# A change to a kernel

A Trainium2 kernel in Tile for eight cores. Each change is traced through the code before it is run; then its result is given, and at the end why.

## The inputs

From the reference program:

~~~python
D_MODEL = 2048
BATCH = 1
SEQ = 1024
DEPTH = 1
ATTN_HEAD_DIM = 64
ATTN_WIDTH = D_MODEL // 2
ATTN_HEADS = ATTN_WIDTH // ATTN_HEAD_DIM
ATTN_KV_HEADS = ATTN_HEADS // 4
ATTN_GROUP = ATTN_HEADS // ATTN_KV_HEADS
ATTN_KV_COLS = ATTN_KV_HEADS * ATTN_HEAD_DIM
WINDOW = 128
BLOCK = 128
HALO = -(-WINDOW // BLOCK)
N_BUCKETS = 32
MAX_DISTANCE = 128
RET_WIDTH = D_MODEL - ATTN_WIDTH
RET_HEADS = 8
RET_VAL_DIM = RET_WIDTH // RET_HEADS
RET_KEY_DIM = RET_VAL_DIM // 2
RET_QK_COLS = RET_HEADS * RET_KEY_DIM
CHUNK = 128
ROPE_BASE = 10000.0
MIX_WIDTH = ATTN_WIDTH + RET_WIDTH
SPLIT_SIZES = (ATTN_WIDTH, ATTN_KV_COLS, ATTN_KV_COLS, ATTN_WIDTH,
               RET_QK_COLS, RET_QK_COLS, RET_WIDTH, RET_WIDTH)
IN_WIDTH = sum(SPLIT_SIZES)
EPS = 1e-6
kernel_name = 'hymba_swa_retention_block'
_drawn_inputs = setup_float32
def setup_float32(seed: int = 0) -> dict:
    key = jax.random.key(0)
    ks = jax.random.split(key, 12)
    f32 = jnp.float32
    x = jax.random.normal(ks[0], (BATCH, SEQ, D_MODEL), f32)
    norm_w = 1.0 + 0.02 * jax.random.normal(ks[1], (DEPTH, D_MODEL), f32)
    w_in = jax.random.normal(ks[2], (DEPTH, D_MODEL, IN_WIDTH), f32) * D_MODEL ** -0.5
    attn_sink = 0.5 * jax.random.normal(ks[3], (DEPTH, ATTN_HEADS), f32)
    rel_bias = 0.1 * jax.random.normal(ks[4], (N_BUCKETS, ATTN_HEADS), f32)
    attn_out_norm_w = 1.0 + 0.02 * jax.random.normal(ks[5], (DEPTH, ATTN_WIDTH), f32)
    scales = jnp.log(2.0 ** (5.0 + jnp.arange(RET_HEADS, dtype=f32)) - 1.0)
    ret_decay_fwd = scales[None] + 0.05 * jax.random.normal(ks[6], (DEPTH, RET_HEADS), f32)
    ret_decay_bwd = scales[None] + 0.05 * jax.random.normal(ks[7], (DEPTH, RET_HEADS), f32)
    ret_gn_w = 1.0 + 0.02 * jax.random.normal(ks[8], (DEPTH, RET_WIDTH), f32)
    w_out = jax.random.normal(ks[9], (DEPTH, MIX_WIDTH, D_MODEL), f32) * MIX_WIDTH ** -0.5
    final_norm_w = 1.0 + 0.02 * jax.random.normal(ks[10], (D_MODEL,), f32)
    return {'x': x, 'norm_w': norm_w, 'w_in': w_in, 'attn_sink': attn_sink,
            'rel_bias': rel_bias, 'attn_out_norm_w': attn_out_norm_w,
            'ret_decay_fwd': ret_decay_fwd, 'ret_decay_bwd': ret_decay_bwd,
            'ret_gn_w': ret_gn_w, 'w_out': w_out, 'final_norm_w': final_norm_w}
def setup_float32(seed=0):
    import zlib
    import numpy as np
    out = dict(_drawn_inputs(seed))
    spreads = {}
    factors = {'attn_sink': 8.0, 'attn_out_norm_w': 7.398, 'ret_gn_w': 8.0, 'final_norm_w': 2.863}
    for name, (base, spread) in spreads.items():
        noise = np.random.default_rng([zlib.crc32(name.encode()), seed]).standard_normal(out[name].shape)
        drawn = base * np.exp(spread * noise) if base else spread * noise
        out[name] = __import__('jax').numpy.asarray(drawn.astype(out[name].dtype))
    for name, factor in factors.items():
        out[name] = (out[name] * factor).astype(out[name].dtype)
    return out
def setup_inputs():
    return {k: jnp.asarray(v).astype(jnp.bfloat16) for k, v in setup_float32(0).items()}
~~~

## The kernel

This version passes the check below. Parts that the changes do not touch are left out, as marked.

~~~python
import math
import ml_dtypes
import numpy as np
from concourse import bass, mybir
from concourse.kernels.custom_comms.operand import DstId, remote_transfer
from concourse.libnrt import (
    PhysicalAddress,
    get_dma_mask_from_physical,
    logical_to_physical_core_id as l2p,
)
F32 = mybir.dt.float32
BF = mybir.dt.bfloat16
ALU = mybir.AluOpType
ACTF = mybir.ActivationFunctionType
POOL = mybir.EngineType.Pool
GROUPS = [list(range(8))]
EPS = 1e-6
# ... lines 18 to 84 left out
def kernel(tc, ins, outs):
# ... lines 86 to 89 left out
    t_rope = nc.inline_tensor(_rope_table(), name="tab_rope")
    t_core = nc.inline_tensor(_core_table(), name="tab_core")
    pid_s = nc.sync.partition_id()
    pid_a = nc.scalar.partition_id()
    g_s, g_a = pid_s % 4, pid_a % 4
# ... lines 95 to 99 left out
    ):
        xo = K.tile([128, 4, 512], BF, name="xo")
        xs = ins["x"][:]
        cbf = K.tile([128, 768], BF, name="cbf")
        cf = K.tile([128, 276], F32, name="cf")
        rope = K.tile([128, 4, 2, 64], F32, name="rope")
        lrm = K.tile([128, 2], F32, name="lrm")
        nwb = K.tile([128, 4], BF, name="nwb")
# ... lines 108 to 111 left out
        wo = K.tile([128, 16, 512], BF, name="wo")
# ... lines 113 to 115 left out
        dec = K.tile([128, 4], BF, name="dec")
        rb = K.tile([33, 4], BF, name="rb")
        w_in = ins["w_in"][:][0]
        win_w = w_in.rearrange("(j i p) c -> i p j c", j=4, i=4, p=128)
        win_k = w_in.rearrange("(k p) c -> p k c", p=128)
        w0v = w0[:, :, 0:512].rearrange("p (j i) c -> i p j c", i=4)
        def cols(base, width, gg):
            return bass.ds(gg * width + base, width)
        def bcast(ap, n, parts):
            return bass.AP(tensor=ap.tensor, offset=ap.offset, ap=[[0, parts], [1, n]])
# ... lines 126 to 151 stand in the diff
        stin = K.tile([128, 4, 4], F32, name="stin")
        kT = K.tile([128, 2, 768], BF, name="kT")
        vh = K.tile([128, 2, 64], BF, name="vh")
        E = K.tile([128, 2, 128], F32, name="E")
        AG = [K.tile([128, 4, 257], F32, name=f"AG{c}") for c in range(4)]
        xTf = K.tile([128, 4, 257], F32, name="xTf")
        xTo = xTf[:].bitcast(BF)
        nc.gpsimd.memset(xTf[:, :, 256:257], 0.0)
        FT = [xTf[:]] + [K.tile([128, 4, 257], F32, name=f"FT{c}")[:] for c in range(1, 4)]
        FT += [w0f[:, 4 * c:4 * c + 4, :] for c in range(4)]
# ... lines 162 to 169 left out
        def arms(fn):
            for arm in tc.SwitchCoreId([POOL]):
                base = arm.logical - arm.logical % 8
                fn(arm, base, arm.logical % 8)
        def dst_of(arm, base, r):
            return PhysicalAddress.from_phys(l2p(base + r, arm.node_id_4))
        def group_send(cc, sends, local=None):
            def f(arm, base, me):
                half, g = me // 4, me % 4
                for sem, dst, src in sends:
                    ts = []
                    for j in range(4):
                        pa = dst_of(arm, base, half * 4 + j)
                        ts.append(remote_transfer(
                            dst_ids=[DstId(rid=pa.rid, pnc=pa.pnc)], dma_engine_mask=0xF << (4 * j),
                            remote_sem=sem.sem, src=src, dst=dst(g)))
                    cc.remote_dma_fused(ts, local_sem=local)
                if local is not None:
# ... lines 188 to 194 stand in the diff
            junk = K.tile([128, 512], BF, name="junk")
            for i in range(4):
                pt = PS.tile([128, 4, 128], BF, name=f"xt{i}", tag=("s", "s", "tr", "tr")[i], bufs=2)
                for c in range(4):
                    nc.tensor.transpose(pt[:, c, :], xo[:, c, i * 128:(i + 1) * 128], ident)
                nc.vector.tensor_scalar(out=xTo[:, i, 0:512], in0=pt[:].rearrange("p c t -> p (c t)"),
                                        scalar1=nw[:, i:i + 1], scalar2=None, op0=ALU.mult)
            for c in range(4):
                nc.vector.tensor_tensor_reduce(out=junk[:], in0=xo[:, c, :], in1=xo[:, c, :], scale=1.0, scalar=0.0,
                                               op0=ALU.mult, op1=ALU.add, accum_out=ss[:, c:c + 1])
            with tc.collective(replica_groups=GROUPS, sems=8,
                               shared_outs=[t[:] for t in xT] + [stin[:], kT[:], vh[:], E[:]]) as cc:
                sends = [(cc.sems[i], lambda g, i=i: xT[i][:, g, :], xTo[:, i, 0:512]) for i in range(4)]
                sends.append((cc.sems[4], lambda g: stin[:, g, :], ss[:]))
                group_send(cc, sends, local=cc.sems[7])
                for i in range(4):
# ... lines 211 to 217 stand in the diff
                            nc.tensor.matmul(p0[c][:], lhsT=xT[i][:, j, c * 128:(c + 1) * 128], rhs=w0[:, 4 * j + i, 0:512],
                                             start=(i == 0 and j == 0), stop=(i == 3 and j == 3))
# ... lines 220 to 231 stand in the diff
                nc.sync.dma_start(out=w1[:, :, 256:384], in_=win_k[:, :, cols(2560, 128, g_s)])
                nc.sync.dma_start(out=lrm[:], in_=t_core[:][bass.ds(pid_s * 128, 128), :])
                nc.sync.dma_start(out=snk[:], in_=bcast(ins["attn_sink"][:], 4, 128))
                nc.sync.dma_start(out=w2[:, :, 0:256], in_=win_k[:, :, cols(1536, 256, g_s)])
                nc.sync.dma_start(out=w2[:, :, 256:512], in_=win_k[:, :, cols(4608, 256, g_s)])
                nc.sync.dma_start(out=par[:, 0:256], in_=bcast(ins["attn_out_norm_w"][:], 256, 128))
                nc.sync.dma_start(out=par[:, 256:512], in_=bcast(ins["ret_gn_w"][:], 256, 128))
                nc.sync.dma_start(out=fnw[:], in_=bcast(ins["final_norm_w"][:], 512, 128))
                nc.sync.dma_start(out=wo[:], in_=ins["w_out"][:][0].rearrange("(k p) c -> p k c", p=128))
# ... lines 241 to 244 left out
                nc.vector.tensor_scalar(out=rl[:], in0=dec[:], scalar1=-1.0, scalar2=0.0, op0=ALU.mult, op1=ALU.max)
                nc.vector.tensor_scalar(out=ab[:], in0=dec[:], scalar1=0.0, scalar2=None, op0=ALU.max)
                nc.vector.tensor_tensor(out=ab[:], in0=ab[:], in1=rl[:], op=ALU.add)
                nc.scalar.activation(out=ab[:], in_=ab[:], func=ACTF.Exp, scale=-1.0)
                nc.scalar.activation(out=ab[:], in_=ab[:], func=ACTF.Ln, bias=1.0)
                nc.vector.tensor_tensor(out=lg[:, 0:4], in0=ab[:], in1=rl[:], op=ALU.add)
                nc.vector.tensor_scalar(out=lg[:, 0:4], in0=lg[:, 0:4], scalar1=-1.0, scalar2=None, op0=ALU.mult)
                lgv = lg[:, 0:4].rearrange("p (h d) -> d p h", d=2)
                nc.vector.tensor_scalar(out=lg[:, 4:6], in0=lgv[0], scalar1=cf[:, 270:271], scalar2=None, op0=ALU.mult)
                nc.vector.scalar_tensor_tensor(out=lg[:, 4:6], in0=lgv[1], scalar=cf[:, 271:272], in1=lg[:, 4:6],
                                               op0=ALU.mult, op1=ALU.add)
                dk = K.tile([128, 8], F32, name="dk")
                nc.vector.tensor_tensor(out=dk[:, 0:4], in0=cf[:, 256:260], in1=lg[:, 0:4], op=ALU.mult)
                nc.vector.tensor_tensor(out=dk[:, 4:8], in0=cf[:, 260:264], in1=lg[:, 0:4], op=ALU.mult)
                nc.scalar.activation(out=dk[:], in_=dk[:], func=ACTF.Exp)
                ce = K.tile([128, 2, 5], F32, name="ce")
# ... lines 261 to 264 left out
                DT = K.tile([128, 2, 128], F32, name="DT")
                for h in range(2):
                    nc.vector.tensor_scalar(out=DT[:, h, :], in0=cf[:, 128:256], scalar1=lg[:, 2 * h + 1:2 * h + 2],
                                            scalar2=None, op0=ALU.mult)
                    nc.vector.scalar_tensor_tensor(out=DT[:, h, :], in0=cf[:, 0:128], scalar=lg[:, 2 * h:2 * h + 1],
                                                   in1=DT[:, h, :], op0=ALU.mult, op1=ALU.add)
                nc.scalar.activation(out=DT[:], in_=DT[:], func=ACTF.Exp)
                sink = K.tile([128, 4], F32, name="sink")
                nc.vector.tensor_copy(sink[:], snk[:])
                g0(2, range(4))
                bias = K.tile([128, 4, 384], BF, name="bias")
                biasL = K.tile([128, 4, 384], BF, name="biasL")
                biasR = K.tile([128, 4, 384], BF, name="biasR")
                for h in range(4):
                    pb = PS.tile([128, 384], F32, name="pb", tag="s", bufs=2)
                    nc.tensor.matmul(pb[:], lhsT=flip, rhs=brev[:, h, :], start=True, stop=True)
                    nc.scalar.copy(bias[:, h, :], pb[:])
                nc.gpsimd.tensor_copy(biasL[:, :, 128:384], bias[:, :, 128:384])
                nc.gpsimd.tensor_copy(biasR[:, :, 0:256], bias[:, :, 0:256])
                nc.vector.tensor_scalar(out=biasL[:, :, 0:128], in0=bias[:, :, 0:128], scalar1=lrm[:, 0:1],
                                        scalar2=None, op0=ALU.add)
                nc.vector.tensor_scalar(out=biasR[:, :, 256:384], in0=bias[:, :, 256:384], scalar1=lrm[:, 1:2],
                                        scalar2=None, op0=ALU.add)
                rst = K.tile([128, 4], F32, name="rst")
                rst8 = K.tile([128, 4], F32, name="rst8")
                rsth = K.tile([128, 4], F32, name="rsth")
                mh = cf[:, 269:270]
                nc.vector.tensor_reduce(out=rst[:], in_=stin[:].rearrange("p s c -> p c s"),
                                        axis=mybir.AxisListType.X, op=ALU.add)
                nc.vector.tensor_scalar(out=rst[:], in0=rst[:], scalar1=1.0 / 2048, scalar2=EPS, op0=ALU.mult, op1=ALU.add)
# ... lines 295 to 300 stand in the diff
                T = K.tile([128, 2, 128], F32, name="T")
                KV = K.tile([128, 4, 2, 128], F32, name="KV")
                nc.vector.memset(L[0:64, 0], 0.0)
                nc.vector.memset(L[64:128, 3], 0.0)
                def rope_op(ps, sc, c, nm, n=2):
                    t1 = W.tile([128, 2, 64], F32, name="t1" + nm)
                    t2 = W.tile([128, 2, 64], F32, name="t2" + nm)
                    r = W.tile([128, 2, 64], BF, name="r" + nm, bufs=n)
                    v = ps.rearrange("p (h e) -> p h e", h=2)
                    for t, s in ((t1, 0), (t2, 1)):
                        nc.vector.scalar_tensor_tensor(
                            out=t[:], in0=v, scalar=sc, in1=rope[:, c, s, :].unsqueeze(1).to_broadcast([128, 2, 64]),
                            op0=ALU.mult, op1=ALU.mult)
                    nc.vector.tensor_tensor(
                        out=r[:].rearrange("p h (i s) -> p (h i) s", s=2), in0=t1[:].rearrange("p h (i s) -> p (h i) s", s=2),
                        in1=t2[:].rearrange("p h (i s) -> p (h i) s", s=2)[:, :, ::-1], op=ALU.add)
                    return r
                def decay_op(r, d, nm, n=2):
                    o = W.tile([128, 2, 2, 64], BF, name=nm, bufs=n)
                    for h in range(2):
                        nc.gpsimd.tensor_tensor(
                            out=o[:, h], in0=r[:, h, :].unsqueeze(1).to_broadcast([128, 2, 64]),
                            in1=d[:, 2 * h:2 * h + 2].unsqueeze(2).to_broadcast([128, 2, 64]), op=ALU.mult)
                    return o
                kds = {}
                def kpost(c):
                    ps = p0[c]
                    s1 = rst[:, c:c + 1]
                    kr = rope_op(ps[:, 0:128], rst8[:, c:c + 1], c, "k", 4)
                    nc.scalar.activation(out=vav[:, c, :], in_=ps[:, 192:512], func=ACTF.Copy, scale=s1)
                    kk = W.tile([128, 2, 64], BF, name="kk", bufs=4)
                    nc.scalar.activation(out=kk[:], in_=ps[:, 128:192].unsqueeze(1).to_broadcast([128, 2, 64]),
                                         func=ACTF.Copy, scale=s1)
                    kds[c] = kk, kr, decay_op(kr, dk[:, 0:4], "kd", 4)
                def kt(c):
                    kk, kr, kd = kds[c]
                    tr = PS.tile([128, 2, 128], BF, name="ktr", tag="tr", bufs=2)
                    nc.tensor.transpose(tr[:, 0, :], kk[:].rearrange("p a b -> p (a b)"), ident)
                    nc.tensor.transpose(tr[:, 1, :], kr[:].rearrange("p a b -> p (a b)"), ident)
                    nc.scalar.copy(kT[:, :, (c + 1) * 128:(c + 2) * 128], tr[:])
                def kv(c):
                    kd = kds[c][2]
                    kv = PS.tile([128, 2, 128], F32, name="kv", tag="r", bufs=1)
                    for h in range(2):
# ... lines 345 to 360 stand in the diff
                    if part == 0:
                        G[c]["p1"] = PS.tile([128, 384], F32, name="p1", tag="mm", bufs=2)
# ... lines 363 to 369 stand in the diff
                        qr = rope_op(ps[:, 256:384], rst[:, c:c + 1], c, "q")
                        qd = decay_op(qr, dk[:, 4:8], "qd")
                        G[c]["q"] = qa, qr, qd
                def qt(c):
                    qa, qr, qd = G[c]["q"]
                    tr = PS.tile([128, 5, 128], BF, name="qtr", tag="tr", bufs=2)
# ... lines 376 to 381 stand in the diff
                    nc.vector.tensor_copy(qz[64:128, :, 1, :], tr[64:128, 0:3, :])
                    nc.scalar.copy(qdT[:], tr[:, 3:5, :])
                def g2mm(c, part):
                    if part == 0:
                        G[c]["p2"] = PS.tile([128, 512], F32, name="p2", tag="mm", bufs=2)
                    ps = G[c]["p2"]
# ... lines 388 to 394 stand in the diff
                        nc.scalar.activation(out=th[:], in_=ps[:], func=ACTF.Tanh, scale=sc)
                        nc.vector.scalar_tensor_tensor(out=gs[:], in0=ps[:], scalar=sc, in1=par[:], op0=ALU.mult, op1=ALU.mult)
                        nc.vector.scalar_tensor_tensor(out=gs[:], in0=th[:], scalar=1.0, in1=gs[:], op0=ALU.add, op1=ALU.mult)
# ... lines 398 to 429 stand in the diff
                        g["o"] = PS.tile([128, 4, 64], F32, name="ao", tag="o", bufs=1)
                    o = g["o"]
                    for e in range(2):
                        for b in range(3):
                            blk = c + b - 1
# ... lines 435 to 452 stand in the diff
                                                       in1=L[:, c, h, :], op0=ALU.mult, op1=ALU.add)
                def rs_(c):
                    g = G[c]
                    S = PS.tile([128, 2, 128], F32, name="Sr", tag="r", bufs=1)
# ... lines 457 to 463 stand in the diff
                    for h in range(2):
# ... lines 465 to 509 stand in the diff
                    kw = dict(pid=pa.pnc, routing_id=pa.rid, dma_engine_mask=m)
                    if me < 4:
                        cc.remote_dma(kT[:, 0, 0:128], kT[:, 0, 512:640], remote_sem=cc.sems[5], **kw)
                        cc.remote_dma(vh[:, 0, :], vav[:, 3, 0:64], remote_sem=cc.sems[5], **kw)
                        cc.remote_dma(E[0:64], T[0:64], remote_sem=cc.sems[6], **kw)
                    else:
                        cc.remote_dma(kT[:, 0, 640:768], kT[:, 0, 128:256], remote_sem=cc.sems[5], **kw)
                        cc.remote_dma(vh[:, 1, :], vav[:, 0, 0:64], remote_sem=cc.sems[5], **kw)
                        cc.remote_dma(E[64:128], T[64:128], remote_sem=cc.sems[6], **kw)
# ... lines 519 to 548 stand in the diff
                fsend(c, pf)
            def final(b):
                f = FT[b]
                sa = W.tile([128, 1], F32, name="sf")
                st = W.tile([128, 4], F32, name="stf")
                nc.vector.tensor_tensor_reduce(out=st[:], in0=f[:, :, 256:257].rearrange("p s o -> p (s o)"), in1=cf[:, 272:276],
                                               scale=1.0, scalar=EPS, op0=ALU.mult, op1=ALU.add, accum_out=sa[:])
                nc.gpsimd.tensor_tensor(out=sa[:], in0=sa[:], in1=mh, op=ALU.pow)
                fo = W.tile([128, 4, 512], BF, name="fo")
                for h in range(2):
                    nc.vector.tensor_scalar(out=fo[:, 2 * h:2 * h + 2, :], in0=f[:, 2 * h:2 * h + 2, 0:256].bitcast(BF), scalar1=sa[:],
                                            scalar2=None, op0=ALU.mult)
# ... lines 561 to 563 left out
            with tc.collective(replica_groups=GROUPS, sems=12,
                               shared_outs=[t[:] for t in AG] + FT) as c2:
                def fsend(c, pf):
                    def f(arm, base, me):
                        b = (me // 4) * 4 + c
                        pa = dst_of(arm, base, 0)
                        m = get_dma_mask_from_physical(l2p(base + me, arm.node_id_4), l2p(base, arm.node_id_4)) if me else 0xFFFF
                        c2.remote_dma(FT[b][:, me % 4, :], pf[:], remote_sem=c2.sems[4 + b], pid=pa.pnc,
                                      routing_id=pa.rid, dma_engine_mask=m)
                        if me == 0:
                            tot = [16, 0]
                            for r in range(1, 8):
                                m = get_dma_mask_from_physical(l2p(base + r, arm.node_id_4), l2p(base, arm.node_id_4))
                                tot[r // 4] += bin(m).count("1")
                            c2.wait_inc(c2.sems[4 + c], tot[0], acquire=[FT[c]])
                            c2.wait_inc(c2.sems[8 + c], tot[1], acquire=[FT[4 + c]])
                    arms(f)
                def send(c):
                    group_send(c2, [(c2.sems[c], lambda g: AG[c][:, g, :], G[c]["pay"][:])])
                    c2.wait_inc(c2.sems[c], 16, acquire=[AG[c][:]])
# ... lines 584 to 656 stand in the diff
                final(7)
~~~

## The check

Each version is built for the chip and then run in the instruction-level simulator with its race detector on. The run must end, and the outputs must be finite and agree with the reference within bounds. A version can fail by a data race, a semaphore race, a deadlock, NaN or inf, wrong values, a read of memory that it has not written, or a refusal by the build. The simulator fills memory that was never written with NaN and refuses most reads of bytes that still belong to an earlier tile. Tile gives a tile its slot at its first write; tiles of one tag take their slots in the order in which the code first writes them, while other ready work may be reordered; a deadlock over slots is found when the kernel is built.

## Change 1, to the kernel above

~~~diff
--- before.py
+++ after.py
@@ -126,26 +126,24 @@
         def xload(eng, c):
             eng.dma_start(out=xo[:, c, :], in_=xs[0, c * 128:(c + 1) * 128, :])
         def w0load(i):
-            for base, width, o in ((3072, 128, 0), (1024, 64, 128), (1280, 64, 192), (3584, 256, 256)):
-                nc.sync.dma_start(out=w0v[i][:, :, o:o + width], in_=win_w[i][:, :, cols(base, width, g_s)])
-        nc.scalar.dma_start(out=nwb[:], in_=ins["norm_w"][:][0, :].rearrange("(i p) -> p i", p=128))
+            nc.sync.dma_start(out=w0v[i][:, :, 0:128], in_=win_w[i][:, :, cols(3072, 128, g_s)])
+            nc.scalar.dma_start(out=w0v[i][:, :, 128:192], in_=win_w[i][:, :, cols(1024, 64, g_a)])
+            nc.sync.dma_start(out=w0v[i][:, :, 192:256], in_=win_w[i][:, :, cols(1280, 64, g_s)])
+            nc.sync.dma_start(out=w0v[i][:, :, 256:512], in_=win_w[i][:, :, cols(3584, 256, g_s)])
+        dv = dec[:].rearrange("p (h d) -> d p h", d=2)
         xload(nc.sync, 0)
         nc.scalar.dma_start(out=cbf[:, 0:256], in_=t_bf[:][:, 0:256])
         xload(nc.sync, 1)
-        xload(nc.scalar, 2)
-        w0load(0)
         xload(nc.scalar, 3)
+        xload(nc.sync, 2)
+        nc.scalar.dma_start(out=nwb[:], in_=ins["norm_w"][:][0, :].rearrange("(i p) -> p i", p=128))
         nc.scalar.dma_start(out=rb[0:32, :], in_=ins["rel_bias"][:])
         nc.scalar.dma_start(out=cbf[0:33, 256:768], in_=t_bf[:][0:33, 256:768])
-        w0load(1)
-        dv = dec[:].rearrange("p (h d) -> d p h", d=2)
+        w0load(0)
         nc.scalar.dma_start(out=dv[0], in_=bcast(ins["ret_decay_fwd"][:], 2, 128))
         nc.scalar.dma_start(out=dv[1], in_=bcast(ins["ret_decay_bwd"][:], 2, 128))
+        w0load(1)
         nc.scalar.dma_start(out=cf[:], in_=t_f32[:])
-        w0load(2)
-        nc.scalar.dma_start(out=rope[:].rearrange("p a b c -> p (a b c)"),
-                            in_=t_rope[:][bass.ds((pid_a // 4) * 128, 128), :])
-        w0load(3)
         ident = cbf[:, 0:128]
         flip = cbf[:, 128:256]
         xT = [K.tile([128, 4, 512], BF, name=f"xT{i}") for i in range(4)]
@@ -188,7 +186,7 @@
                     cc.wait_inc(local, 16 * len(sends), acquire_for_writing=[src for _, _, src in sends],
                                 block_collective=True)
             arms(f)
-        with tc.manual_schedule(engines={mybir.EngineType.PE}):
+        with tc.manual_schedule(engines={mybir.EngineType.PE, mybir.EngineType.DVE, mybir.EngineType.Activation, POOL}):
             nw = K.tile([128, 4], F32, name="nw")
             nc.vector.tensor_copy(nw[:], nwb[:])
             ss = K.tile([128, 4], F32, name="ss")
@@ -211,7 +209,7 @@
                     cc.wait_inc(cc.sems[i], 16, acquire=[xT[i][:]])
                 cc.wait_inc(cc.sems[4], 16, acquire=[stin[:]])
                 nc.vector.memset(rb[32:33, :], 1.0)
-                p0 = [PS.tile([128, 512], F32, name=f"p0_{c}", tag=("o", "mm", "mm", "r")[c], bufs=(1, 2, 2, 1)[c]) for c in range(4)]
+                p0 = [PS.tile([128, 512], F32, name=f"p0_{c}", tag=("mm", "o", "r", "mm")[c], bufs=(2, 1, 1, 2)[c]) for c in range(4)]
                 def g0(i, order):
                     for c in order:
                         for j in range(4):
@@ -220,12 +218,16 @@
                 pe = PS.tile([4, 512], F32, name="pe", tag="s", bufs=2)
                 nc.tensor.matmul(pe[:], lhsT=rb[:], rhs=cbf[0:33, 256:768], start=True, stop=True)
                 ext = K.tile([4, 512], BF, name="ext")
-                nc.scalar.copy(ext[:], pe[:])
+                nc.vector.tensor_copy(ext[:], pe[:])
                 dext = DR.tile([4, 512], BF, name="dext")
-                nc.scalar.dma_start(out=dext[:], in_=ext[:])
+                nc.sync.dma_start(out=dext[:], in_=ext[:])
                 brev = W.tile([128, 4, 384], BF, name="brev", tag="fo")
+                w0load(2)
+                w0load(3)
+                nc.scalar.dma_start(out=rope[:].rearrange("p a b c -> p (a b c)"),
+                                    in_=t_rope[:][bass.ds((pid_a // 4) * 128, 128), :])
                 dap = dext[:]
-                nc.scalar.dma_start(out=brev[:], in_=bass.AP(tensor=dap.tensor, offset=dap.offset,
+                nc.sync.dma_start(out=brev[:], in_=bass.AP(tensor=dap.tensor, offset=dap.offset,
                                                              ap=[[1, 128], [512, 4], [1, 384]]))
                 g0(0, range(4))
                 nc.sync.dma_start(out=w1[:, :, 0:256], in_=win_k[:, :, cols(0, 256, g_s)])
@@ -295,6 +297,8 @@
                 nc.gpsimd.tensor_tensor(out=rst[:], in0=rst[:], in1=mh.to_broadcast([128, 4]), op=ALU.pow)
                 nc.vector.tensor_scalar(out=rst8[:], in0=rst[:], scalar1=0.125, scalar2=None, op0=ALU.mult)
                 nc.vector.tensor_scalar(out=rsth[:], in0=rst[:], scalar1=0.5, scalar2=None, op0=ALU.mult)
+                for c in range(1, 4):
+                    nc.gpsimd.memset(FT[c], 0.0)
                 g0(3, (0, 3, 1, 2))
                 vav = K.tile([128, 4, 320], BF, name="vav")
                 L = K.tile([128, 4, 2, 128], F32, name="L")
@@ -345,16 +349,16 @@
                         nc.tensor.matmul(kv[:, h, :], lhsT=kd[:, h].rearrange("p a b -> p (a b)"),
                                          rhs=vav[:, c, 64 + 128 * h:192 + 128 * h], start=True, stop=True)
                     nc.scalar.copy(KV[:, c], kv[:])
-                def states():
-                    for c in range(4):
-                        for h in range(2):
-                            dst = L[0:64, c + 1, h, :] if c < 3 else T[0:64, h, :]
-                            nc.vector.scalar_tensor_tensor(out=dst, in0=L[0:64, c, h, :], scalar=ce[0:64, h, 4:5],
-                                                           in1=KV[0:64, c, h, :], op0=ALU.mult, op1=ALU.add)
-                            d = 3 - c
-                            dst = L[64:128, d - 1, h, :] if d > 0 else T[64:128, h, :]
-                            nc.vector.scalar_tensor_tensor(out=dst, in0=L[64:128, d, h, :], scalar=ce[64:128, h, 4:5],
-                                                           in1=KV[64:128, d, h, :], op0=ALU.mult, op1=ALU.add)
+                def st_f(c):
+                    for h in range(2):
+                        dst = L[0:64, c + 1, h, :] if c < 3 else T[0:64, h, :]
+                        nc.vector.scalar_tensor_tensor(out=dst, in0=L[0:64, c, h, :], scalar=ce[0:64, h, 4:5],
+                                                       in1=KV[0:64, c, h, :], op0=ALU.mult, op1=ALU.add)
+                def st_b(c):
+                    for h in range(2):
+                        dst = L[64:128, c - 1, h, :] if c > 0 else T[64:128, h, :]
+                        nc.vector.scalar_tensor_tensor(out=dst, in0=L[64:128, c, h, :], scalar=ce[64:128, h, 4:5],
+                                                       in1=KV[64:128, c, h, :], op0=ALU.mult, op1=ALU.add)
                 G = {c: {} for c in range(4)}
                 St = K.tile([128, 4, 2, 128], BF, name="St")
                 def g1mm(c, part):
@@ -363,7 +367,8 @@
                     for k in range(8 * part, 8 * part + 8):
                         nc.tensor.matmul(G[c]["p1"][:], lhsT=xT[k % 4][:, k // 4, c * 128:(c + 1) * 128], rhs=w1[:, k, :],
                                          start=k == 0, stop=k == 15)
-                    if part == 1:
+                def g1post(c):
+                    if True:
                         ps = G[c]["p1"]
                         qa = W.tile([128, 256], BF, name="qa")
                         nc.scalar.activation(out=qa[:], in_=ps[:, 0:256], func=ACTF.Copy, scale=rst8[:, c:c + 1])
@@ -376,6 +381,9 @@
                     for n, a in enumerate([qa[:, 0:128], qa[:, 128:256], qr[:].rearrange("p a b -> p (a b)"),
                                            qd[:, 0].rearrange("p a b -> p (a b)"), qd[:, 1].rearrange("p a b -> p (a b)")]):
                         nc.tensor.transpose(tr[:, n, :], a, ident)
+                    G[c]["qtr"] = tr
+                def qtpost(c):
+                    tr = G[c]["qtr"]
                     qz = G[c]["qz"] = QZ[ORDER.index(c) % 2]
                     G[c]["qd"] = qdT = W.tile([128, 2, 128], BF, name="qdT")
                     nc.scalar.copy(qz[0:64, :, 0, :], tr[0:64, 0:3, :])
@@ -388,7 +396,9 @@
                     for k in range(8 * part, 8 * part + 8):
                         nc.tensor.matmul(ps[:], lhsT=xT[k % 4][:, k // 4, c * 128:(c + 1) * 128], rhs=w2[:, k, :],
                                          start=k == 0, stop=k == 15)
-                    if part == 1:
+                def g2post(c):
+                    if True:
+                        ps = G[c]["p2"]
                         th = W.tile([128, 512], F32, name="th")
                         gs = W.tile([128, 512], F32, name="gs")
                         sc = rsth[:, c:c + 1]
@@ -398,32 +408,52 @@
                         G[c]["gt"] = gs
                 def sc_(c, hp):
                     g = G[c]
-                    bt = {0: biasL, 3: biasR}.get(c, bias)
                     if hp == 0:
                         for n in ("mx", "nm", "sm"):
                             g[n] = W.tile([128, 4], F32, name=n)
-                    P = g["P", hp] = W.tile([128, 2, 384], BF, name="P")
                     S = [PS.tile([128, 384], F32, name="S", tag="s", bufs=2) for _ in range(2)]
                     for e in range(2):
                         nc.tensor.matmul(S[e][:], lhsT=g["qz"][:, hp, e, :], rhs=kT[:, 0, c * 128:c * 128 + 384], start=True, stop=True)
+                    g["S", hp] = S
+                def scpost(c, hp):
+                    g = G[c]
+                    bt = {0: biasL, 3: biasR}.get(c, bias)
+                    P = g["P", hp] = W.tile([128, 2, 384], BF, name="P")
+                    sbs = []
                     for e in range(2):
                         h = 2 * hp + e
                         sb = W.tile([128, 384], F32, name="sb", bufs=2)
-                        nc.vector.tensor_tensor_reduce(out=sb[:], in0=S[e][:], in1=bt[:, h, :], scale=1.0,
+                        sbs.append(sb)
+                        nc.vector.tensor_tensor_reduce(out=sb[:], in0=g["S", hp][e][:], in1=bt[:, h, :], scale=1.0,
                                                        scalar=sink[:, h:h + 1], op0=ALU.add, op1=ALU.max,
                                                        accum_out=g["mx"][:, h:h + 1])
-                        nc.vector.tensor_scalar(out=g["nm"][:, h:h + 1], in0=g["mx"][:, h:h + 1], scalar1=-1.0, scalar2=None,
-                                                op0=ALU.mult)
-                        nc.scalar.activation(out=P[:, e, :], in_=sb[:], func=ACTF.Exp, bias=g["nm"][:, h:h + 1],
+                    nc.vector.tensor_scalar(out=g["nm"][:, 2 * hp:2 * hp + 2], in0=g["mx"][:, 2 * hp:2 * hp + 2], scalar1=-1.0,
+                                            scalar2=None, op0=ALU.mult)
+                    for e in range(2):
+                        h = 2 * hp + e
+                        nc.scalar.activation(out=P[:, e, :], in_=sbs[e][:], func=ACTF.Exp, bias=g["nm"][:, h:h + 1],
                                              accum_out=g["sm"][:, h:h + 1])
+                def es_(c):
+                    g = G[c]
+                    g["es"] = es = W.tile([128, 4], F32, name="es")
+                    nc.vector.tensor_tensor(out=es[:], in0=sink[:], in1=g["nm"][:], op=ALU.add)
+                    nc.scalar.activation(out=es[:], in_=es[:], func=ACTF.Exp)
+                def rd_(c):
+                    g = G[c]
+                    g["rd"] = rd = W.tile([128, 4], F32, name="rd")
+                    nc.vector.tensor_tensor(out=rd[:], in0=g["es"][:], in1=g["sm"][:], op=ALU.add)
+                    nc.vector.reciprocal(rd[:], rd[:])
                 def ptr(c, hp):
                     g = G[c]
                     tr = PS.tile([128, 6, 128], BF, name="ptr", tag="tr", bufs=2)
                     for e in range(2):
                         for b in range(3):
                             nc.tensor.transpose(tr[:, 3 * e + b, :], g["P", hp][:, e, b * 128:(b + 1) * 128], ident)
+                    g["ptr", hp] = tr
+                def ptpost(c, hp):
+                    g = G[c]
                     g["PT", hp] = W.tile([128, 6, 128], BF, name="PT")
-                    nc.scalar.copy(g["PT", hp][:], tr[:])
+                    nc.scalar.copy(g["PT", hp][:], g["ptr", hp][:])
                 def pv(c, hp):
                     g = G[c]
                     if hp == 0:
@@ -435,18 +465,13 @@
                             v = vh[:, 0, :] if blk < 0 else vh[:, 1, :] if blk > 3 else vav[:, blk, 0:64]
                             nc.tensor.matmul(o[:, 2 * hp + e, :], lhsT=g["PT", hp][:, 3 * e + b, :], rhs=v,
                                              start=b == 0, stop=b == 2)
-                    if hp == 1:
-                        es = W.tile([128, 4], F32, name="es")
-                        rd = W.tile([128, 4], F32, name="rd")
-                        nc.vector.tensor_tensor(out=es[:], in0=sink[:], in1=g["nm"][:], op=ALU.add)
-                        nc.scalar.activation(out=es[:], in_=es[:], func=ACTF.Exp)
-                        nc.vector.tensor_tensor(out=rd[:], in0=es[:], in1=g["sm"][:], op=ALU.add)
-                        nc.vector.reciprocal(rd[:], rd[:])
-                        g["oa"] = oa = W.tile([128, 4, 64], F32, name="oa")
-                        nc.vector.tensor_tensor(out=oa[:], in0=o[:], in1=rd[:].unsqueeze(2).to_broadcast([128, 4, 64]), op=ALU.mult)
-                        g["pay"] = pay = W.tile([128, 257], F32, name="pay")
-                        nc.scalar.activation(out=junk[:, 0:256], in_=oa[:].rearrange("p a b -> p (a b)"), func=ACTF.Square, scale=1.0 / 32,
-                                             accum_out=pay[:, 256:257])
+                def oa_(c):
+                    g = G[c]
+                    g["oa"] = oa = W.tile([128, 4, 64], F32, name="oa")
+                    nc.vector.tensor_tensor(out=oa[:], in0=g["o"][:], in1=g["rd"][:].unsqueeze(2).to_broadcast([128, 4, 64]), op=ALU.mult)
+                    g["pay"] = pay = W.tile([128, 257], F32, name="pay")
+                    nc.scalar.activation(out=junk[:, 0:256], in_=oa[:].rearrange("p a b -> p (a b)"), func=ACTF.Square, scale=1.0 / 32,
+                                         accum_out=pay[:, 256:257])
                 def state(c):
                     for h in range(2):
                         nc.vector.scalar_tensor_tensor(out=St[:, c, h, :], in0=E[:, h, :], scalar=ce[:, h, c:c + 1],
@@ -457,7 +482,9 @@
                     PR = g["PR"] = W.tile([128, 2, 128], BF, name="PR")
                     nc.tensor.matmul(S[:].rearrange("p a b -> p (a b)"), lhsT=kT[:, 1, (c + 1) * 128:(c + 2) * 128],
                                      rhs=g["qz"][:, 2].rearrange("p a b -> p (a b)"), start=True, stop=True)
-                    nc.vector.tensor_tensor(out=PR[:], in0=S[:], in1=DT[:], op=ALU.mult)
+                    g["Sr"] = S
+                def rspost(c):
+                    nc.vector.tensor_tensor(out=G[c]["PR"][:], in0=G[c]["Sr"][:], in1=DT[:], op=ALU.mult)
                 def ro_(c):
                     g = G[c]
                     ro = PS.tile([128, 2, 128], F32, name="ro", tag="r", bufs=1)
@@ -465,45 +492,67 @@
                         nc.tensor.matmul(ro[:, h, :], lhsT=g["PR"][:, h, :], rhs=vav[:, c, 64 + 128 * h:192 + 128 * h],
                                          start=True, stop=False)
                         nc.tensor.matmul(ro[:, h, :], lhsT=g["qd"][:, h, :], rhs=St[:, c, h, :], start=False, stop=True)
+                    g["ro"] = ro
+                def ropost(c):
+                    g = G[c]
+                    ro = g["ro"]
                     bs = W.tile([128, 2, 6], F32, name="bs")
-                    mv = W.tile([128, 2, 2], F32, name="mv")
-                    rs = W.tile([128, 2], F32, name="rs")
-                    g["rn"] = rn = W.tile([128, 2, 128], F32, name="rn")
+                    g["mv"] = mv = W.tile([128, 2, 2], F32, name="mv")
+                    g["rs"] = rs = W.tile([128, 2], F32, name="rs")
                     for h in range(2):
                         nc.vector.bn_stats(out=bs[:, h, :], in_=ro[:, h, :])
+                    for h in range(2):
                         nc.vector.bn_aggr(out=mv[:, h, :], in_=bs[:, h, :])
                     nc.vector.tensor_scalar(out=rs[:], in0=mv[:, :, 1], scalar1=EPS, scalar2=None, op0=ALU.add)
                     nc.gpsimd.tensor_tensor(out=rs[:], in0=rs[:], in1=mh.to_broadcast([128, 2]), op=ALU.pow)
-                    for h in range(2):
-                        nc.vector.tensor_scalar(out=rn[:, h, :], in0=ro[:, h, :], scalar1=mv[:, h, 0:1], scalar2=rs[:, h:h + 1],
-                                                op0=ALU.subtract, op1=ALU.mult)
+                def rn_(c):
+                    g = G[c]
+                    g["rn"] = rn = W.tile([128, 2, 128], F32, name="rn")
+                    for h in range(2):
+                        nc.vector.tensor_scalar(out=rn[:, h, :], in0=g["ro"][:, h, :], scalar1=g["mv"][:, h, 0:1],
+                                                scalar2=g["rs"][:, h:h + 1], op0=ALU.subtract, op1=ALU.mult)
                 def mix(c):
                     g = G[c]
-                    mx = W.tile([128, 512], BF, name="mixed")
+                    g["mixed"] = mx = W.tile([128, 512], BF, name="mixed")
                     gt = g["gt"]
                     nc.vector.tensor_tensor(out=mx[:, 0:256], in0=g["oa"][:].rearrange("p a b -> p (a b)"), in1=gt[:, 0:256], op=ALU.mult)
                     nc.vector.tensor_tensor(out=mx[:, 256:512], in0=g["rn"][:].rearrange("p a b -> p (a b)"), in1=gt[:, 256:512], op=ALU.mult)
+                def mt(c):
+                    g = G[c]
                     tr = PS.tile([128, 4, 128], BF, name="mtr", tag="tr", bufs=2)
                     for t in range(4):
-                        nc.tensor.transpose(tr[:, t, :], mx[:, t * 128:(t + 1) * 128], ident)
+                        nc.tensor.transpose(tr[:, t, :], g["mixed"][:, t * 128:(t + 1) * 128], ident)
                     nc.scalar.copy(g["pay"][:, 0:256].bitcast(BF), tr[:].rearrange("p a b -> p (a b)"))
-                for c in (0, 3, 1, 2):
-                    kpost(c)
+                kpost(0)
+                kpost(3)
                 g1mm(1, 0)
                 g1mm(1, 1)
                 kt(0)
                 kt(3)
+                kpost(1)
+                kpost(2)
+                g1post(1)
                 g1mm(2, 0)
                 kt(1)
                 kt(2)
                 kv(0)
+                st_f(0)
                 qt(1)
+                qtpost(1)
                 kv(3)
+                st_b(3)
                 g1mm(2, 1)
                 kv(1)
+                st_f(1)
                 kv(2)
-                states()
+                st_f(2)
+                st_f(3)
                 sc_(1, 0)
+                scpost(1, 0)
+                st_b(2)
+                st_b(1)
+                st_b(0)
+                g1post(2)
                 def halo(arm, base, me):
                     pa = dst_of(arm, base, me ^ 4)
                     m = get_dma_mask_from_physical(l2p(base + me, arm.node_id_4), l2p(base + (me ^ 4), arm.node_id_4))
@@ -519,30 +568,25 @@
                 arms(halo)
                 cc.wait_inc(cc.sems[5], 16, acquire=[kT[:, 0, 0:128], kT[:, 0, 640:768], vh[:]])
                 cc.wait_inc(cc.sems[6], 8, acquire=[E[:]])
-            for c in range(1, 4):
-                nc.gpsimd.memset(FT[c], 0.0)
-            def op(c, part):
-                ag = AG[c]
-                a = ag[:].bitcast(BF)
-                if part == 0:
-                    R = PS.tile([128, 512], F32, name="R", tag="mm", bufs=2)
-                    for n in range(8):
-                        j, t = n // 2, n % 2
-                        nc.tensor.matmul(R[:], lhsT=a[:, j, 256 + t * 128:384 + t * 128], rhs=wo[:, 8 + n, :], start=n == 0, stop=n == 7)
-                    G[c]["y"] = y = W.tile([128, 512], F32, name="y")
-                    nc.vector.tensor_tensor(out=y[:], in0=R[:], in1=xo[:, c, :], op=ALU.add)
-                    G[c]["sa"] = sa = W.tile([128, 1], F32, name="sa")
-                    st = W.tile([128, 4], F32, name="st")
-                    nc.vector.tensor_tensor_reduce(out=st[:], in0=ag[:, :, 256:257].rearrange("p s o -> p (s o)"), in1=cf[:, 272:276],
-                                                   scale=1.0, scalar=EPS, op0=ALU.mult, op1=ALU.add, accum_out=sa[:])
-                    nc.gpsimd.tensor_tensor(out=sa[:], in0=sa[:], in1=mh, op=ALU.pow)
-                    return
-                A = PS.tile([128, 512], F32, name="A", tag="mm", bufs=2)
-                for n in range(8):
-                    j, t = n // 2, n % 2
-                    nc.tensor.matmul(A[:], lhsT=a[:, j, t * 128:128 + t * 128], rhs=wo[:, n, :], start=n == 0, stop=n == 7)
+            def op(c, w, lo=0, hi=8):
+                a = AG[c][:].bitcast(BF)
+                if lo == 0:
+                    G[c][w] = PS.tile([128, 512], F32, name=w, tag="mm", bufs=2)
+                for n in range(lo, hi):
+                    j, o = n // 2, (n % 2) * 128 + (256 if w == "R" else 0)
+                    nc.tensor.matmul(G[c][w][:], lhsT=a[:, j, o:o + 128], rhs=wo[:, (8 if w == "R" else 0) + n, :],
+                                     start=n == 0, stop=n == 7)
+            def opr(c):
+                G[c]["y"] = y = W.tile([128, 512], F32, name="y")
+                nc.vector.tensor_tensor(out=y[:], in0=G[c]["R"][:], in1=xo[:, c, :], op=ALU.add)
+                G[c]["sa"] = sa = W.tile([128, 1], F32, name="sa")
+                st = W.tile([128, 4], F32, name="st")
+                nc.vector.tensor_tensor_reduce(out=st[:], in0=AG[c][:, :, 256:257].rearrange("p s o -> p (s o)"), in1=cf[:, 272:276],
+                                               scale=1.0, scalar=EPS, op0=ALU.mult, op1=ALU.add, accum_out=sa[:])
+                nc.gpsimd.tensor_tensor(out=sa[:], in0=sa[:], in1=mh, op=ALU.pow)
+            def opa(c):
                 y, sa = G[c]["y"], G[c]["sa"]
-                nc.vector.scalar_tensor_tensor(out=y[:], in0=A[:], scalar=sa[:], in1=y[:], op0=ALU.mult, op1=ALU.add)
+                nc.vector.scalar_tensor_tensor(out=y[:], in0=G[c]["A"][:], scalar=sa[:], in1=y[:], op0=ALU.mult, op1=ALU.add)
                 pf = W.tile([128, 257], F32, name="pf")
                 nc.scalar.activation(out=junk[:], in_=y[:], func=ACTF.Square, scale=2048.0 ** -0.5, accum_out=pf[:, 256:257])
                 nc.vector.tensor_tensor(out=pf[:, 0:256].bitcast(BF), in0=y[:], in1=fnw[:], op=ALU.mult)
@@ -584,73 +628,135 @@
                 g2mm(1, 0)
                 sc_(1, 1)
                 rs_(1)
+                scpost(1, 1)
+                rspost(1)
+                es_(1)
                 g2mm(1, 1)
                 ptr(1, 0)
+                ptpost(1, 0)
+                qt(2)
+                qtpost(2)
+                g2post(1)
+                rd_(1)
                 state(1)
-                qt(2)
                 g1mm(0, 0)
                 pv(1, 0)
                 ptr(1, 1)
+                ptpost(1, 1)
                 ro_(1)
+                ropost(1)
+                g1mm(0, 1)
+                rn_(1)
                 sc_(2, 0)
-                g1mm(0, 1)
+                scpost(2, 0)
+                g1post(0)
                 pv(1, 1)
                 g2mm(2, 0)
+                oa_(1)
+                mix(1)
                 sc_(2, 1)
                 rs_(2)
+                mt(1)
+                send(1)
+                scpost(2, 1)
+                rspost(2)
+                es_(2)
                 g2mm(2, 1)
-                mix(1)
-                send(1)
                 ptr(2, 0)
+                ptpost(2, 0)
+                qt(0)
+                qtpost(0)
+                g2post(2)
+                rd_(2)
                 state(2)
-                qt(0)
                 g1mm(3, 0)
                 pv(2, 0)
                 ptr(2, 1)
+                ptpost(2, 1)
                 ro_(2)
+                ropost(2)
+                g1mm(3, 1)
+                rn_(2)
                 sc_(0, 0)
-                g1mm(3, 1)
+                scpost(0, 0)
+                g1post(3)
                 pv(2, 1)
                 g2mm(0, 0)
+                oa_(2)
+                mix(2)
                 sc_(0, 1)
                 rs_(0)
+                mt(2)
+                send(2)
+                scpost(0, 1)
+                rspost(0)
+                es_(0)
                 g2mm(0, 1)
-                mix(2)
-                send(2)
                 ptr(0, 0)
+                ptpost(0, 0)
+                qt(3)
+                qtpost(3)
+                g2post(0)
+                rd_(0)
                 state(0)
-                qt(3)
                 g2mm(3, 0)
                 pv(0, 0)
                 ptr(0, 1)
+                ptpost(0, 1)
                 ro_(0)
+                ropost(0)
+                g2mm(3, 1)
+                rn_(0)
                 sc_(3, 0)
-                g2mm(3, 1)
+                scpost(3, 0)
+                g2post(3)
                 pv(0, 1)
-                op(1, 0)
+                op(1, "R")
+                oa_(0)
+                mix(0)
                 sc_(3, 1)
                 rs_(3)
-                op(1, 1)
-                mix(0)
+                mt(0)
                 send(0)
+                scpost(3, 1)
+                rspost(3)
+                es_(3)
+                op(1, "A")
                 ptr(3, 0)
+                ptpost(3, 0)
+                opr(1)
+                opa(1)
+                rd_(3)
                 state(3)
-                op(2, 0)
+                op(2, "R")
                 pv(3, 0)
                 ptr(3, 1)
+                ptpost(3, 1)
                 ro_(3)
-                op(2, 1)
+                ropost(3)
+                opr(2)
+                op(2, "A", 0, 4)
+                rn_(3)
                 pv(3, 1)
-                op(0, 0)
+                op(2, "A", 4, 8)
+                oa_(3)
                 mix(3)
+                op(0, "R", 0, 4)
+                mt(3)
                 send(3)
-                op(0, 1)
+                opa(2)
+                op(0, "R", 4, 8)
+                opr(0)
+                op(0, "A")
                 final(1)
                 final(5)
-                op(3, 0)
+                opa(0)
+                op(3, "R")
+                opr(3)
+                op(3, "A")
                 final(2)
                 final(6)
-                op(3, 1)
+                opa(3)
                 final(0)
                 final(4)
                 final(3)
~~~

### Trace

1. Hunks in order.
   - Loads: `w0load` is split between SP and ACT. The order of xo, nwb, rb, cbf, cf and dec loads changes. `w0load(2)`, `w0load(3)` and rope move later.
   - `manual_schedule` now fixes DVE, ACT and Pool order besides PE.
   - p0 tags become ("mm","o","r","mm").
   - `ext` is evacuated by DVE, and dext/brev DMAs go to SP.
   - The FT[1..3] memsets move into the first collective.
   - `states` splits into `st_f`/`st_b`. Evacuations split into `g1post`, `qtpost`, `g2post`, `scpost`, `ptpost`, `es_`, `rd_`, `oa_`, `rspost`, `ropost`, `rn_`, `mt`, `opr` and `opa`.
   - The main sequence is rewritten; nm is now written two columns at a time.

2. Loads. The four pieces of `w0load` cover 0:128, 128:192, 192:256 and 256:512, with bases 3072, 1024, 1280 and 3584, as before. The ACT piece uses `g_a`, defined beside `g_s`. `w0load(2)` and `w0load(3)` stand before `g0(2, range(4))` and `g0(3, ...)`. Rope stands before `kpost(0)`, its first reader. Every moved load still precedes its reader in the code.

3. ext and brev. `nc.vector.tensor_copy(ext[:], pe[:])` reads PSUM and writes bf16 to SBUF, which VectorE may do. The DRAM pair is now both on SP. The Trainium skill, DMA page, says two DMAs on one queue are not ordered by it, so a completion wait is needed. dext is a pool tile, and brev's pattern is built on its tensor, so the read-after-write remains a tracked dependency. The pattern's last element is 127+1536+383 = 2046, inside 2048.

4. FT memsets. Could a remote FT write land before the memset? FT belongs to `shared_outs` of c2 only. The memset now precedes that collective by more than before, and FT[1..3] have no other use earlier. FT[0] (xTf, source of the first sends) is not included. Closed by `for c in range(1, 4)`.

5. Tag mm, two slots. First writes: p0_0, p0_3, p1(1), p1(2), p2(1), p1(0), p2(2), p1(3), p2(0), p2(3), R1, A1, R2, A2, R0, A0, R3, A3.
   - p1(1) waits for p0_0, freed by `kpost(0)`. p1(2) waits for p0_3, freed by `kpost(3)`. Both stand before `g1mm(1, 0)`.
   - Middle: p1(3) needs p1(0), read by `g1post(0)` earlier. p2(3) needs p1(3), read by `g1post(3)` earlier.
   - End: R1 needs `g2post(0)`, A1 `g2post(3)`, R2 `opr(1)`, A2 `opa(1)`, R0 `opr(2)`, A0 `opa(2)`, R3 `opr(0)`, A3 `opa(0)`. Each stands before its taker.
   - A2 and R0 are live together, but in two slots, so in two banks; their start flags do not meet.

6. Tags o, r, s, tr.
   - o: p0_1 is freed by `kpost(1)`, then each ao by `oa_(c)`: `oa_(1)` before `pv(2, 0)`, `oa_(2)` before `pv(0, 0)`, `oa_(0)` before `pv(3, 0)`.
   - r: p0_2 is freed by `kpost(2)` before `kv(0)`. Each kv is copied inside `kv`. Sr is freed by `rspost`, and ro by `rn_`: `rn_(1)` precedes `rs_(2)`, `rn_(2)` precedes `rs_(0)`, `rn_(0)` precedes `rs_(3)`.
   - s: each `scpost` precedes the next `sc_`.
   - tr: each kt, qt, ptr and mt has its evacuation before the second allocation after it.

   No PSUM slot cycle. The bank total stays 2+2+2+1+1 = 8.

7. Recurrences. `st_f(0)` reads L[0:64,0] (memset) and KV 0. Then 1, 2 and 3 follow; 3 writes T[0:64], and KV 3 is already copied. `st_b(3)` reads L[64:128,3] (memset), writes slot 2, then `st_b(2)`, `st_b(1)`, `st_b(0)` follow, the last writing T[64:128]. All stand before `halo`, which sends T. The arithmetic is the old one.

8. W tiles on one in-order ACT and DVE. The W pool's default `bufs` is in the omitted lines 95-99, so lifetimes are tested at one buffer first.
   - mx, nm, sm: last read by `rd_(c)` at the latest, before the next column's `scpost`. th, gs: `mix(1)` stands before `g2post(2)`. y: `opa(2)` before `opr(0)`. oa, rn, PT, mixed, rd: each last read precedes the next first write.
   - P: `scpost(1, 1)` stands before `ptr(1, 0)`, so at one buffer ACT waits for PE. PE gets there through `g2mm(1, 1)` without later ACT work, so that resolves.
   - qdT: `qtpost(2)` stands before `ro_(1)`, which reads qdT(1). At one buffer the ACT copy would wait for `ro_(1)`. That needs `state(1)` on DVE, which follows `g2post(1)` there, whose last operation needs `th` from ACT behind the blocked copy. That would be a cycle.

9. Is qdT single-buffered? The line is `W.tile([128, 2, 128], BF, name="qdT")`, with no `bufs`. Explicit `bufs=2` on sb hints at a default other than 2, but PS tiles also always state theirs. The aliasing of FT onto w0 and xTf, and of brev onto fo, hints at scarce space. That fits a default of two: resident tiles come to about 156 KB, and W to about 54 KB at two buffers against 31 KB at one, with about 208 KiB usable. The total rests on partly unseen shapes. With two buffers qdT(2) takes the second slot, and qdT(0) needs `ro_(1)`, which stands before `qtpost(0)`; no cycle. The deciding line is left out, so this stays open but leans harmless.

10. QZ. `QZ[ORDER.index(c) % 2]` alternates. If ORDER is 1, 2, 0, 3, as the sequence has it, `qtpost(0)` rewrites the buffer of c=1, last read by `sc_(1, 1)` and `rs_(1)`, both long before. ORDER is not printed.

11. Pool order and cores. If the collective waits sit in Pool order, `send(c)` waits for four cores that all run sends 1, 2, 0, 3. Core 0's `final(1)` and `final(5)` wait for every core's `opa(1)`, which needs sends 1, 2 and 0 only; core 0 has issued those before. `final(1)` on core 0 stands after `send(3)`, so other cores are not held by it. No cross-core cycle, and no semaphore or count is altered.

12. New names and operands. `g["S", hp]`, `g["ptr", hp]`, `g["ro"]`, `g["mv"]`, `g["rs"]`, `g["mixed"]`, `G[c]["R"]` and `G[c]["A"]` are set before use. `scpost` writes both mx columns before the `[128, 2]` negate, and the Exp then reads `nm[:, h:h + 1]`. `es_` comes after `scpost(c, 1)`, so all four nm columns exist. `op` keeps start at n == 0 and stop at n == 7 over its split 0:4, 4:8. Column offset (n % 2)*128 + 256 for R, and wo index 8+n, equal the old ones. GpSimd gets only SBUF operands.

13. Weighing. The printed lines show no wrong value, unordered access or PSUM slot cycle. The riskiest point is qdT's copy in `qtpost(2)` before `ro_(1)` under fixed ACT and DVE order; a second W slot, which the space layout suggests, closes it. The forecast is a pass, with a build-time slot deadlock as the main alternative.

Verdict before the run: it passes the check (chance of passing: 72 in 100).

### Result

The version passed the check.

## Why change 1 passed

A near version deadlocked:

~~~text
concourse.bass_interp.DeadlockException: Deadlock detected!
Tile p1_3465 (needed by I-3466, InstMatmult from kernel.py::368) is waiting for a slot of tag 'mm' of pool 'ps' (bufs=2); all of that tag's slots are held by p0_1_3284, p0_2_3285.
If the tiles on a line above must be live at the same time, raise bufs= for their tag or give some of them another tag.
Core 0, ins I-3467, InstMatmult from kernel.py::368 deadlocked waiting for instruction I-3466, InstMatmult from kernel.py::368 to start in instruction I-3467
Core 0, ins I-3468, InstMatmult from kernel.py::368 deadlocked waiting for instruction I-3467, InstMatmult from kernel.py::368 to start in instruction I-3468
[cut]
~~~

From that version to this one:

~~~diff
--- before.py
+++ after.py
@@ -128,6 +128,6 @@
         def w0load(i):
             nc.sync.dma_start(out=w0v[i][:, :, 0:128], in_=win_w[i][:, :, cols(3072, 128, g_s)])
-            nc.sync.dma_start(out=w0v[i][:, :, 128:256].rearrange("p j (s c) -> p j s c", s=2),
-                              in_=win_w[i][:, :, 1024:1536].rearrange("p j (s c) -> p j s c", s=2)[:, :, :, cols(0, 64, g_s)])
+            nc.scalar.dma_start(out=w0v[i][:, :, 128:192], in_=win_w[i][:, :, cols(1024, 64, g_a)])
+            nc.sync.dma_start(out=w0v[i][:, :, 192:256], in_=win_w[i][:, :, cols(1280, 64, g_s)])
             nc.sync.dma_start(out=w0v[i][:, :, 256:512], in_=win_w[i][:, :, cols(3584, 256, g_s)])
         dv = dec[:].rearrange("p (h d) -> d p h", d=2)
@@ -210,5 +210,5 @@
                 cc.wait_inc(cc.sems[4], 16, acquire=[stin[:]])
                 nc.vector.memset(rb[32:33, :], 1.0)
-                p0 = [PS.tile([128, 512], F32, name=f"p0_{c}", tag=("o", "mm", "mm", "r")[c], bufs=(1, 2, 2, 1)[c]) for c in range(4)]
+                p0 = [PS.tile([128, 512], F32, name=f"p0_{c}", tag=("mm", "o", "r", "mm")[c], bufs=(2, 1, 1, 2)[c]) for c in range(4)]
                 def g0(i, order):
                     for c in order:
~~~

It passes because the new `mm` order can always drain. `manual_schedule` now also fixes DVE and ACT order, and the code runs `kpost(0)`, `kpost(3)`, `g1mm(1, 0)`, `kt(0)`, `kt(3)`, and only then `kpost(1)`, `kpost(2)`. With tags `("mm", "o", "r", "mm")` the two `mm` slots hold p0_0 and p0_3, both read by the kposts before p1's first matmul.

The near version tagged `("o", "mm", "mm", "r")`. Its message says p1 waits for `mm` while p0_1 and p0_2 hold both slots. Those are read by `kpost(1)` and `kpost(2)`, whose ACT copies follow `nc.scalar.copy(kT...)` of `kt(0)` and `kt(3)`; those wait for PE transposes queued behind p1's matmuls. The message names the slot and its holders; the ACT link is read from the code. Rule, from the check text: a tile gets its slot at first write, and a deadlock over slots is found when the kernel is built. The near diff's other hunk, in `w0load`, touches no `mm` slot.

The old kernel had those tags safely: all four kposts stood before `g1mm(1, 0)`.

p0_1 and p0_2 now hold `o` and `r`, freed before `pv(1, 0)` and `kv(0)`.

On a chip. No chip run of this version is shown, and a pass in the simulator leaves that open.

The trace in hindsight. Step 5 decided it: "p1(1) waits for p0_0, freed by `kpost(0)`"; its slot list recounts correctly. It did not say that the old tags fail in the new order.

Step 8 is incomplete: "th, gs: `mix(1)` stands before `g2post(2)`" is true, but `g2post(3)` precedes `mix(0)`. At one buffer gs(3) would wait for a read later on the same DVE order, a deadlock. The pass therefore shows at least two `gs` buffers, and, as neither `gs` nor `qdT` states `bufs`, two for `qdT` too.

Step 13's "riskiest point is qdT's copy" proved harmless, since the second slot it hoped for exists; it did not see that `gs` hangs on the same default. The near run broke on `mm`, under tags that this version does not have.

Steps 8 and 9 rested on the unprinted W default, step 10 on unprinted ORDER.

To carry over. When evacuations move past matmuls under a fixed engine order, list for each PSUM tag who holds its slots at the next tile's first write, and check that their readers stand before it on every engine; do the same for work tiles.
